# A change to a kernel

A Trainium2 kernel in Tile. Each change is traced through the code before it is run; then its result is given, and at the end why.

## The inputs

From the reference program:

~~~python
D_MODEL = 2048
BATCH = 1
SEQ = 256
DEPTH = 1
HEAD_DIM = 128
N_ATTN_HEADS = 8
ATTN_WIDTH = N_ATTN_HEADS * HEAD_DIM
MOBA_BLOCK = 256
MOBA_TOPK = 3
Q_CHUNK = 32
ROPE_THETA = 10000.0
SSM_WIDTH = D_MODEL // 2
SSM_GROUP = 16
SSM_GROUPS = SSM_WIDTH // SSM_GROUP
SSM_STATE = 64
FFN_HIDDEN = 5632
CONV_WIDTH = 3
N_BRANCHES = 2
N_MOD = 6
IN_WIDTH = 3 * ATTN_WIDTH + SSM_WIDTH + N_BRANCHES * D_MODEL
EPS = 1e-6
NEG_INF = -1e30
kernel_name = 'moba_s5_gated_hybrid_block'
~~~

The reference program's inputs, by name, type and shape:

~~~text
x: float32 [1, 256, 2048]
c: float32 [1, 2048]
positions: int32 [1, 256]
w_mod: float32 [1, 2048, 12288]
b_mod: float32 [1, 12288]
norm1_g: float32 [1, 2048]
w_in: float32 [1, 2048, 8192]
q_norm_g: float32 [1, 128]
k_norm_g: float32 [1, 128]
ssm_lambda_re: float32 [1, 64, 64]
ssm_lambda_im: float32 [1, 64, 64]
ssm_log_dt: float32 [1, 64]
ssm_b_re: float32 [1, 64, 64, 16]
ssm_b_im: float32 [1, 64, 64, 16]
ssm_c_re: float32 [1, 64, 16, 64]
ssm_c_im: float32 [1, 64, 16, 64]
ssm_d: float32 [1, 1024]
w_glu: float32 [1, 1024, 1024]
b_glu: float32 [1, 1024]
w_attn_br: float32 [1, 1024, 2048]
w_ssm_br: float32 [1, 1024, 2048]
w_out: float32 [1, 2048, 2048]
norm2_g: float32 [1, 2048]
w_up: float32 [1, 2048, 11264]
conv_w: float32 [1, 3, 11264]
conv_b: float32 [1, 11264]
w_down: float32 [1, 5632, 2048]
~~~

## The kernel

This version passes the check below.

~~~python
import math
from contextlib import ExitStack
import numpy as np
import concourse.bass as bass
import concourse.tile as tile
from concourse import mybir
from concourse._compat import with_exitstack
F32 = mybir.dt.float32
F32R = mybir.dt.float32r
BF16 = mybir.dt.bfloat16
I32 = mybir.dt.int32
AF = mybir.ActivationFunctionType
ALU = mybir.AluOpType
AX = mybir.AxisListType
PSUM = bass.MemoryType.PSUM
D = 2048
S = 256
H = 8
DH = 128
HID = 5632
EPS = 1e-6
NEG = -2.0 ** 100
RND = 12582912.0
def _parts(value, bits, n):
    out = []
    for i in range(n - 1):
        e = math.floor(math.log2(abs(value))) + 1
        q = 2.0 ** (e - bits)
        p = math.floor(value / q) * q
        out.append(p)
        value -= p
    out.append(float(np.float32(value)))
    return out
@with_exitstack
def block_kernel(ctx: ExitStack, tc: tile.TileContext, I, out):
    nc = tc.nc
    V, A, PE, DMA = nc.vector, nc.scalar, nc.tensor, nc.sync
    const = ctx.enter_context(tc.tile_pool(name="const", bufs=1))
    wp = ctx.enter_context(tc.tile_pool(name="wp", bufs=1))
    act = ctx.enter_context(tc.tile_pool(name="act", bufs=1))
    sm = ctx.enter_context(tc.tile_pool(name="sm", bufs=2))
    ps = ctx.enter_context(tc.tile_pool(name="ps", bufs=1, space=PSUM))
    def mm_tile(shape, name):
        return ps.tile(shape, F32, name=name, tag="mm", bufs=2)
    def bu_tile(shape, name):
        return ps.tile(shape, F32, name=name, tag="bu", bufs=1)
    def py_tile(shape, name):
        return ps.tile(shape, F32, name=name, tag="py", bufs=1)
    def m1_tile(shape, name):
        return ps.tile(shape, F32, name=name, tag="m1", bufs=1)
    def e8(name, dt=F32, shape=(128, 8, 256)):
        return act.tile(list(shape), dt, name=name, tag="e8", bufs=5)
    def pair(kind, c, name, dt=F32R):
        return act.tile([128, 2, 256], dt, name=name, tag=f"{kind}{c}", bufs=1)
    def pairs(kind, c0, n, name):
        tiles = [pair(kind, c, name) for c in range(c0, c0 + n)]
        return lambda k: tiles[k // 2][:, k % 2]
    def head(name, dt=F32):
        return act.tile([128, 256], dt, name=name, tag="head", bufs=16)
    def w4(name, shape, dt=F32):
        if int(np.prod(shape[1:])) > 512:
            return post.tile(list(shape), dt, name=name, tag="w8", bufs=2)
        return sm.tile(list(shape), dt, name=name, tag="w4", bufs=2)
    def wsrc(w, kb, c0):
        return w[kb, c0 // 512]
    CHUNKS = (2, 2, 4, 4, 4)
    EARLY = (2, 1, 1, 1, 1)
    RAW, MRAW, WB, RB = 5, 4, 3, 2
    FIRST = 2
    LATE = 6
    X_AT = (12, 17, 26, 30)
    R_SET, R_SCAN, R_SCAN2, R_QK, R_ATT = 0.9, 0.95, 1.6, 2.0, 2.2
    R_LAST, R_GAP, R_PAP, R_GLU, R_PPP, R_OUT, R_FFN = 1.0, 1.3, 1.3, 0.6, 0.4, 0.9, 0.34
    plan = []
    loaded = []
    place = {"load": 0}
    ring = {"w": lambda: wp.tile([128, 2, 512], F32, name="raw", tag="raw", bufs=RAW)}
    room = {"w": RAW, "mod": MRAW}
    held = {"w": 0, "mod": 0}
    def ring_of(i):
        return "mod" if plan[i][0] == "m" and "mod" in ring else "w"
    def load_next():
        kind, src, _ = plan[place["load"]]
        r = ring_of(place["load"])
        held[r] += 1
        raw = ring[r]()
        if r == "mod" and "lo" in place:
            V.tensor_copy(raw[:, 0, 0:1], place["lo"][:, 0, 0:1].bitcast(F32))
        flat = raw.rearrange("p a b -> p (a b)")
        DMA.dma_start(flat, src)
        loaded.append((raw, r))
        place["load"] += 1
    behind = {}
    def after(inst, earlier):
        tc.add_manual_dep(inst.ins, earlier.ins.name,
                          mybir.DependencyInfo(mybir.DependencyClass.NoSync, mybir.DependencyReason.DATA),
                          reason="order")
    def follow(inst):
        if "mod" in behind:
            after(inst, behind.pop("mod"))
    def unload(i):
        held[loaded[i][1]] -= 1
        loaded[i] = None
    def load_ahead():
        while place["load"] < len(plan):
            r = ring_of(place["load"])
            if held[r] >= room[r]:
                break
            load_next()
    def load_until(i):
        while place["load"] <= i and place["load"] < len(plan):
            load_next()
    bg = []
    agenda = {}
    clock = {"step": 0}
    def later(n, fn):
        agenda.setdefault(clock["step"] + n, []).append(fn)
    def spread(g, rate, first=False):
        bg.insert(0 if first else len(bg), [g, rate, 0.0])
    def run_bg():
        for entry in list(bg):
            entry[2] += entry[1]
            while entry[2] >= 1.0:
                entry[2] -= 1.0
                if next(entry[0], None) is None:
                    bg.remove(entry)
                    break
    def take_back(g):
        bg[:] = [entry for entry in bg if entry[0] is not g]
    def drain(g):
        for _ in g:
            pass
        take_back(g)
    hi_lo = {}
    def split_hi(i):
        hi = wp.tile([128, 2, 512], F32R, name="whi", tag="whi", bufs=WB)
        A.copy(hi, loaded[i][0])
        hi_lo[i] = [hi, None]
    def split_lo(i):
        lo = wp.tile([128, 2, 512], F32R, name="wlo", tag="wlo", bufs=WB)
        V.tensor_sub(lo, loaded[i][0], hi_lo[i][0].bitcast(F32))
        hi_lo[i][1] = lo
        place["lo"] = lo
        unload(i)
    weights = []
    done = {"plan": 0, "hi": 0}
    def add_weights(src, fn):
        weights.append(len(plan))
        plan.append(("w", src, fn))
    def add_mod(src, fn):
        plan.append(("m", src, fn))
    def split_ahead(n):
        while done["hi"] <= n + WB - 1 and done["hi"] < len(weights):
            load_until(weights[done["hi"]])
            split_hi(weights[done["hi"]])
            split_lo(weights[done["hi"]])
            done["hi"] += 1
    def go(end=None):
        while done["plan"] < (len(plan) if end is None else end):
            i = done["plan"]
            kind, _, fn = plan[i]
            if kind == "m":
                load_until(i)
                load_ahead()
                fn(loaded[i][0])
                unload(i)
                done["plan"] += 1
                continue
            split_ahead(weights.index(i, max(0, done["hi"] - 4)))
            load_ahead()
            fn(*hi_lo.pop(i))
            for f in agenda.pop(clock["step"], []):
                f()
            run_bg()
            clock["step"] += 1
            done["plan"] += 1
    def flush():
        while agenda:
            clock["step"] = min(agenda)
            for f in agenda.pop(clock["step"]):
                f()
    def chan_block(name, w, c0, kbs, act_hi, act_lo, post, k0=0, w0=None, seed=None, groups=None):
        st = {}
        def step(u, hi, lo):
            if u == 0:
                if groups:
                    st["m"] = []
                    for make, ms in zip((mm_tile, bu_tile, py_tile), groups):
                        part = make([128, len(ms), 256], name)
                        st["m"] += [part[:, i] for i in range(len(ms))]
                else:
                    st["p"] = mm_tile([128, 4, 256], name)
                    st["m"] = [st["p"][:, m] for m in range(4)]
                if seed is not None:
                    src = seed()
                    if isinstance(src, list):
                        for m in range(4):
                            A.copy(st["m"][m], src[m])
                    else:
                        A.copy(st["p"].rearrange("p a b -> p (a b)"), src)
            p = st["m"]
            starts = [ms[0] for ms in groups] if groups else (0, 2)
            for m in range(4):
                ms = slice(128 * m, 128 * m + 128)
                for k in range(2):
                    kk = k0 + 2 * u + k
                    first = u == 0 and k == 0 and seed is None
                    follow(PE.matmul(p[m], hi[:, k, ms], act_hi(kk), start=first and m in starts,
                                     stop=False, skip_group_check=True))
                    PE.matmul(p[m], hi[:, k, ms], act_lo(kk), start=False, stop=False,
                              skip_group_check=True)
                    PE.matmul(p[m], lo[:, k, ms], act_hi(kk), start=False,
                              stop=u == kbs - 1 and k == 1, skip_group_check=True)
                for ms in groups if groups and u == kbs - 1 else ():
                    if ms[-1] == m:
                        post(p, ms)
            if u == kbs - 1 and not groups:
                later(1, lambda: post(st["p"]))
        for u in range(kbs):
            add_weights(wsrc(w, (w0 if w0 is not None else k0 // 2) + u, c0),
                        lambda hi, lo, u=u: step(u, hi, lo))
    def tok_block(name, w, c0, kbs, act_hi, act_lo, post, k0=0, seed=None):
        st = {}
        def step(u, hi, lo):
            if u == 0:
                st["p"] = mm_tile([128, 2, 512], name)
                if seed is not None:
                    A.copy(st["p"], seed())
            p = st["p"]
            for k in range(2):
                kk = k0 + 2 * u + k
                for t in range(2):
                    ts = slice(128 * t, 128 * t + 128)
                    follow(PE.matmul(p[:, t], act_hi(kk)[:, ts], hi[:, k],
                                     start=u == 0 and k == 0 and seed is None, stop=False,
                                     skip_group_check=True))
                    PE.matmul(p[:, t], act_hi(kk)[:, ts], lo[:, k], start=False, stop=False,
                              skip_group_check=True)
                    PE.matmul(p[:, t], act_lo(kk)[:, ts], hi[:, k], start=False,
                              stop=(u == kbs - 1 and k == 1), skip_group_check=True)
            if u == kbs - 1:
                later(1, lambda: post(p))
        for u in range(kbs):
            add_weights(wsrc(w, k0 // 2 + u, c0), lambda hi, lo, u=u: step(u, hi, lo))
    G = nc.gpsimd
    p0 = const.tile([128, 272], F32, name="p0")
    p1 = const.tile([128, 496], F32, name="p1")
    HI, LO = [None] * 8, [None] * 8
    h_hi = lambda k: HI[k // 2][:, k % 2]
    h_lo = lambda k: LO[k // 2][:, k % 2]
    scr = e8("scr", shape=(128, 2048))
    used = [0]
    def take(*shape, dt=F32):
        size = int(np.prod(shape))
        a = scr[:, used[0]:used[0] + size]
        used[0] += size
        assert used[0] <= 2048
        a = a if dt == F32 else a.bitcast(dt)
        if len(shape) == 2:
            a = a.rearrange("p (a b) -> p a b", b=shape[1])
        return a
    A.dma_start(p0, I["p0"])
    xT = [pair("lo", c, "xT", F32) for c in range(8)]
    for c in range(8):
        DMA.dma_start(xT[c].rearrange("p a n -> p (a n)"), I["xT"][c])
    cpad = const.tile([128, 16, 32], F32, name="cpad")
    G.memset(cpad, 0.0)
    ones = const.tile([128, 128], F32, name="ones")
    G.memset(ones, 1.0)
    p2 = take(416)
    norm1_g, norm2_g, b_mod, ident = p0[:, 16:32], p0[:, 32:48], p0[:, 48:144], p0[:, 144:272]
    ssm_d, b_glu, conv_b = p1[:, 0:8], p1[:, 8:16], p1[:, 16:104]
    conv_w, mask = p1[:, 104:368].rearrange("p (i n) -> p i n", i=3), p1[:, 368:496]
    ident_b = const.tile([128, 128], BF16, name="ident_b")
    mask_b = const.tile([128, 128], BF16, name="mask_b")
    A.activation(cpad[:, :, 0], p0[:, 0:16], AF.Silu)
    def rsqrt(y, v, t):
        V.tensor_scalar(y.bitcast(I32), v.bitcast(I32), -0.5, 1597463007.0, op0=ALU.mult, op1=ALU.add)
        for _ in range(3):
            V.scalar_tensor_tensor(t, y, -0.5, y, op0=ALU.mult, op1=ALU.mult)
            V.tensor_mul(t, t, v)
            V.scalar_tensor_tensor(y, t, 1.5, y, op0=ALU.add, op1=ALU.mult)
    two_pi = 2.0 * math.pi
    def reduce_2pi(x, k):
        for period, parts in ((two_pi * 8192.0, _parts(two_pi * 8192.0, 8, 6)),
                              (two_pi, _parts(two_pi, 10, 4)),
                              (two_pi, _parts(two_pi, 10, 4))):
            V.tensor_scalar(k, x, 1.0 / period, RND, op0=ALU.mult, op1=ALU.add)
            V.tensor_scalar(k, k, RND, None, op0=ALU.subtract)
            for c in parts:
                V.scalar_tensor_tensor(x, k, -c, x, op0=ALU.mult, op1=ALU.add)
            yield 1
        V.tensor_scalar(x, x, math.pi, -math.pi, op0=ALU.min, op1=ALU.max)
    def sincos(s, c, x, k):
        V.scalar_tensor_tensor(k, x, -1.0, x, op0=ALU.mult, op1=ALU.max)
        V.tensor_scalar(k, k, -1.0, math.pi / 2, op0=ALU.mult, op1=ALU.add)
        A.activation(s, x, AF.Sin)
        A.activation(c, k, AF.Sin)
    def exp_exact(y, x, k, r, ki):
        V.tensor_scalar(x, x, 88.72, -100.0, op0=ALU.min, op1=ALU.max)
        V.tensor_scalar(k, x, 1.0 / math.log(2.0), RND, op0=ALU.mult, op1=ALU.add)
        V.tensor_scalar(k, k, RND, None, op0=ALU.subtract)
        l1, l2 = _parts(math.log(2.0), 16, 2)
        V.scalar_tensor_tensor(r, k, -l1, x, op0=ALU.mult, op1=ALU.add)
        V.scalar_tensor_tensor(r, k, -l2, r, op0=ALU.mult, op1=ALU.add)
        yield 1
        V.tensor_scalar(y, r, 1.0 / 40320.0, None, op0=ALU.mult)
        for i in range(7, 0, -1):
            V.scalar_tensor_tensor(y, y, 1.0 / math.factorial(i), r, op0=ALU.add, op1=ALU.mult)
        yield 1
        V.tensor_scalar(y, y, 1.0, None, op0=ALU.add)
        V.tensor_scalar(k, k, 126.0, 0.0, op0=ALU.add, op1=ALU.max)
        V.tensor_scalar(ki, k, 8388608.0, None, op0=ALU.mult)
        V.tensor_mul(y, y, ki.bitcast(F32))
        V.tensor_scalar(y, y, 2.0, None, op0=ALU.mult)
    def mod_block(part, k0, nk, finish, ps_tile, lag=0):
        st = {}
        n = 128 * nk
        per = 1024 // n
        def step(kb, raw):
            if kb == 0:
                st["p"] = ps_tile([128, n], "modp")
            raw = raw.rearrange("p a b -> p (a b)").rearrange("p (k n) -> p k n", n=n)
            for i in range(per):
                k = per * kb + i
                r0 = 32 * (k % 4)
                mm = PE.matmul(st["p"][r0:r0 + 32], cpad[:, k], raw[:, i], start=k < 4, stop=k >= 12,
                               tile_position=(0, r0))
                if "mod" in behind:
                    after(mm, behind["mod"])
                behind["mod"] = mm
            if kb == 16 // per - 1:
                rows = sm.tile([128, n], F32, name="rows", tag="rows", bufs=RB)
                A.copy(rows, st["p"])
                if lag:
                    later(lag, lambda: finish(rows))
                else:
                    finish(rows)
        at = 32 * (0, 1, 3, 4).index(part) + 8 * (k0 // 4) + 2 * (k0 % 4)
        parts = [(I["w_m"][at + kb], lambda raw, kb=kb: step(kb, raw)) for kb in range(16 // per)]
        size = max(1, 4 // per)
        return [parts[i:i + size] for i in range(0, len(parts), size)]
    def cols_of(rows, part, k0, nk, dst):
        p = m1_tile([128, nk, 128], "modt")
        for m in range(nk):
            PE.transpose(p[:, m], rows[:, 128 * m:128 * m + 128], ident)
        V.tensor_reduce(dst[:, k0:k0 + nk], p[:, :, 0:128:32], axis=AX.X, op=ALU.add)
        V.tensor_add(dst[:, k0:k0 + nk], dst[:, k0:k0 + nk], b_mod[:, 16 * part + k0:16 * part + k0 + nk])
    def gate_block(part, k0, nk, cb, dst):
        st = {}
        base = 16 * (part // 5)
        def step(k, half, raw):
            flat = raw.rearrange("p a b -> p (a b)")
            if k == 0 and half == 0:
                st["s"] = sm.tile([128, nk, 2], F32, name="gsum", tag="gsum")
                V.tensor_copy(st["s"].rearrange("p a b -> p (a b)"), rb[:, 0:2 * nk])
            sums = st["s"]
            V.scalar_tensor_tensor(flat, flat, 1.0, cb[:, 1024 * half:1024 * half + 1024], op0=ALU.mult,
                                   op1=ALU.mult, accum_out=sums[:, k, half:half + 1])
            if k == nk - 1 and half == 1:
                ks = slice(k0, k0 + nk)
                V.tensor_add(dst[:, ks], sums[:, :, 0], sums[:, :, 1])
                V.tensor_add(dst[:, ks], dst[:, ks], b_mod[:, 16 * part + k0:16 * part + k0 + nk])
        return [[(I["w_g"][base + k0 + k, half], lambda raw, k=k, half=half: step(k, half, raw))]
                for k in range(nk) for half in range(2)]
    def silu_rows(pool):
        cb = pool.tile([128, 2048], F32, name="cb")
        G.dma_start(cb, I["c"].to_broadcast([128, 2048]))
        A.activation(cb, cb, AF.Silu)
        return cb
    sh1 = const.tile([128, 16], F32, name="sh1")
    a1 = const.tile([128, 16], F32, name="a1")
    sh2 = const.tile([128, 16], F32, name="sh2")
    a2 = const.tile([128, 16], F32, name="a2")
    g1 = const.tile([128, 16], F32, name="g1")
    g2 = const.tile([128, 16], F32, name="g2")
    def scale_cols(dst, g, k0, nk):
        s = slice(k0, k0 + nk)
        V.scalar_tensor_tensor(dst[:, s], dst[:, s], 1.0, g[:, s], op0=ALU.add, op1=ALU.mult)
    rb = const.tile([128, 256], F32, name="rb")
    def squares(st, ks, src, lag=0):
        if ks[0] == 0:
            st["p"] = py_tile([128, 256], "sqs")
        sq = w4("sq", (128, len(ks), 256))
        A.activation(sq, src, AF.Square)
        def add():
            for i, k in enumerate(ks):
                r0 = 32 * (k % 4)
                PE.matmul(st["p"][r0:r0 + 32], ones[:, 0:32], sq[:, i], start=k < 4, stop=k >= 12,
                          tile_position=(0, r0))
        if lag:
            later(lag, add)
        else:
            add()
    def norm_rows(st, after=None):
        v2 = sm.tile([128, 2], F32, name="v2", tag="v2", bufs=1)
        r2 = sm.tile([128, 2], F32, name="r2", tag="r2", bufs=1)
        t2 = sm.tile([128, 2], F32, name="t2", tag="t2", bufs=1)
        sqs = w4("sqs", (128, 256))
        V.tensor_copy(sqs, st["p"])
        pv = py_tile([128, 2], "pv")
        for t in range(2):
            PE.matmul(pv[:, t:t + 1], sqs[:, 128 * t:128 * t + 128], ones[:, 0:1], start=True, stop=True)
        V.tensor_scalar(v2, pv, 1.0 / (32 * D), EPS, op0=ALU.mult, op1=ALU.add)
        rsqrt(r2, v2, t2)
        pr = py_tile([128, 256], "pr")
        dg = w4("dg", (128, 2, 128))
        if after is not None:
            V.tensor_copy(dg[:, 0, 0:1], after)
        for t in range(2):
            V.tensor_scalar(dg[:, t], ident, r2[:, t:t + 1], None, op0=ALU.mult)
            PE.matmul(pr[:, 128 * t:128 * t + 128], ones, dg[:, t], start=True, stop=True)
        V.tensor_copy(rb, pr)
    def modulate(c, src, a, sh):
        t = w4("t", (128, 2, 256))
        for i in range(2):
            k = 2 * c + i
            V.scalar_tensor_tensor(t[:, i], src[:, i], a[:, k:k + 1], rb, op0=ALU.mult, op1=ALU.mult)
        HI[c], LO[c] = pair("hi", c, "hi"), pair("lo", c, "lo")
        for i in range(2):
            k = 2 * c + i
            A.activation(HI[c][:, i], t[:, i], AF.Identity, bias=sh[:, k:k + 1])
            V.scalar_tensor_tensor(LO[c][:, i], t[:, i], sh[:, k:k + 1], HI[c][:, i].bitcast(F32),
                                   op0=ALU.add, op1=ALU.subtract)
    def make_h(k0, nk):
        for c in range(k0 // 2, (k0 + nk) // 2):
            modulate(c, xT[c], a1, sh1)
    def mod1(k0, nk):
        def sc(rows):
            cols_of(rows, 1, k0, nk, a1)
            scale_cols(a1, norm1_g, k0, nk)
            place["a1"] = k0
        def sh(rows):
            cols_of(rows, 0, k0, nk, sh1)
            make_h(k0, nk)
        return mod_block(1, k0, nk, sc, m1_tile) + mod_block(0, k0, nk, sh, bu_tile)
    ssm_ctx = ExitStack()
    sp = ssm_ctx.enter_context(tc.tile_pool(name="ssm", bufs=1))
    Z = {}
    def s4(name, shape=(128, 2, 2, 256)):
        return sp.tile(list(shape), F32, name=name, tag="s4", bufs=6)
    def setup():
        def hold(elem):
            V.tensor_copy(elem, a1[:, place["a1"]:place["a1"] + 1])
        pos_i = take(2, dt=I32)
        G.dma_start(pos_i, I["positions"])
        V.tensor_copy(p2[:, 0:1], rb[:, 0:1])
        G.dma_start(p2, I["p2"])
        lr, li, ld = p2[:, 0:32], p2[:, 32:64], p2[:, 64:96]
        gq = p2[:, 96:352].rearrange("p (i n) -> p i n", i=2)
        inv = p2[:, 352:416]
        mag = sp.tile([128, 32], F32, name="z_mag")
        Z["mag"] = mag
        x, k, cos, sin, t, cre, cim, den = (take(32) for _ in range(8))
        ki = take(32, dt=I32)
        pos = take(2)
        ang, kk = take(2, 64), take(2, 64)
        cs = [take(2, 64) for i in range(2)]
        bt = s4("bt", (128, 2, 16, 32))
        b12 = s4("b12", (128, 2, 16, 32))
        Z["cre"] = sp.tile([128, 8, 128], F32, name="z_c0")
        Z["cim"] = sp.tile([128, 8, 128], F32, name="z_c1")
        hold(bt[:, 0, 0, 0:1])
        G.dma_start(bt, I["ssm_b"])
        yield 1
        while place["a1"] == 0:
            yield 1
        hold(pos[:, 0:1])
        V.tensor_copy(pos, pos_i)
        for h in range(2):
            V.tensor_scalar(ang[:, h], inv, pos[:, h:h + 1], None, op0=ALU.mult)
        yield 1
        yield from reduce_2pi(ang, kk)
        yield 1
        hold(cre[:, 0:1])
        V.tensor_copy(cre, ld)
        yield from exp_exact(den, cre, k, t, ki)
        V.tensor_mul(x, lr, den)
        V.tensor_mul(cos, li, den)
        yield 1
        yield from exp_exact(mag, x, k, t, ki)
        yield 1
        yield from reduce_2pi(cos, k)
        V.tensor_copy(x, cos)
        yield 1
        sincos(cs[0], cs[1], ang, kk)
        sincos(sin, cos, x, k)
        V.tensor_mul(den, lr, lr)
        V.tensor_mul(t, li, li)
        V.tensor_add(den, den, t)
        V.reciprocal(den, den)
        yield 1
        V.tensor_mul(x, mag, cos)
        V.tensor_scalar(x, x, 1.0, None, op0=ALU.subtract)
        V.tensor_mul(k, mag, sin)
        yield 1
        V.tensor_mul(cre, x, lr)
        V.tensor_mul(t, k, li)
        V.tensor_add(cre, cre, t)
        V.tensor_mul(cre, cre, den)
        V.tensor_mul(cim, k, lr)
        V.tensor_mul(t, x, li)
        V.tensor_sub(cim, cim, t)
        V.tensor_mul(cim, cim, den)
        yield 1
        for i in range(2):
            ta = const.tile([128, 2, 128], F32, name=f"ta{i}")
            tb = const.tile([128, 2, 128], F32, name=f"tb{i}")
            ga = gq[:, i:i + 1, 0:64].to_broadcast([128, 2, 64])
            gb = gq[:, i:i + 1, 64:128].to_broadcast([128, 2, 64])
            V.tensor_mul(ta[:, :, 0:64], cs[1], ga)
            V.tensor_mul(ta[:, :, 64:128], cs[1], gb)
            V.scalar_tensor_tensor(tb[:, :, 0:64], cs[0], -1.0, gb, op0=ALU.mult, op1=ALU.mult)
            V.tensor_mul(tb[:, :, 64:128], cs[0], ga)
            Z["tab", i] = (ta, tb)
            yield 1
        pw = take(2, 32)
        tw = [take(32, 8), take(32, 8)]
        def square():
            t0, t1 = tw[0][:, :, 0], tw[1][:, :, 0]
            V.tensor_mul(t0, pw[:, 0], pw[:, 0])
            V.tensor_mul(t1, pw[:, 1], pw[:, 1])
            V.scalar_tensor_tensor(pw[:, 1], pw[:, 0], 2.0, pw[:, 1], op0=ALU.mult, op1=ALU.mult)
            V.tensor_sub(pw[:, 0], t0, t1)
        def table(c, s):
            V.memset(c[:, :, 0], 1.0)
            V.memset(s[:, :, 0], 0.0)
            n = 1
            while n < 16:
                t0, t1 = tw[0][:, :, 0:n], tw[1][:, :, 0:n]
                bc = pw[:, 0, :, None].to_broadcast([128, 32, n])
                bs = pw[:, 1, :, None].to_broadcast([128, 32, n])
                V.tensor_mul(t0, c[:, :, 0:n], bc)
                V.tensor_mul(t1, s[:, :, 0:n], bs)
                V.tensor_sub(c[:, :, n:2 * n], t0, t1)
                yield 1
                V.tensor_mul(t0, c[:, :, 0:n], bs)
                V.tensor_mul(t1, s[:, :, 0:n], bc)
                V.tensor_add(s[:, :, n:2 * n], t0, t1)
                square()
                n *= 2
                yield 1
        for n in ("rc", "rs", "ns", "gc", "gs"):
            Z[n] = sp.tile([128, 32, 16], F32, name="z_" + n)
        Z["m16"] = sp.tile([128, 32], F32, name="z_m16")
        hold(pw[:, 0, 0:1])
        V.tensor_copy(pw[:, 0], cos)
        V.tensor_copy(pw[:, 1], sin)
        yield from table(Z["rc"], Z["rs"])
        hold(Z["gc"][:, 0, 1:2])
        yield from table(Z["gc"], Z["gs"])
        V.tensor_scalar(Z["ns"], Z["rs"], -1.0, None, op0=ALU.mult)
        m16 = Z["m16"]
        V.tensor_mul(m16, mag, mag)
        for _ in range(3):
            V.tensor_mul(m16, m16, m16)
        yield 1
        for dst, n in ((p1, "p1"), (Z["cre"], "c_re"), (Z["cim"], "c_im")):
            hold(dst[:, 0, 0:1] if n != "p1" else dst[:, 0:1])
            G.dma_start(dst, I[n])
        A.copy(ident_b, ident)
        A.copy(mask_b, mask)
        crb = cre[:, None, :].to_broadcast([128, 16, 32])
        cib = cim[:, None, :].to_broadcast([128, 16, 32])
        Z["b"] = []
        bx2 = [s4("bx", (128, 32, 2, 16)) for i in range(2)]
        for bx in bx2:
            G.memset(bx, 0.0)
        hold(b12[:, 0, 0, 0:1])
        for i in range(2):
            b1, b2 = b12[:, 0], b12[:, 1]
            V.tensor_mul(b1, bt[:, i], crb)
            V.tensor_mul(b2, bt[:, 1 - i], cib)
            if i == 0:
                V.tensor_sub(b1, b1, b2)
            else:
                V.tensor_add(b1, b1, b2)
            bx = bx2[i]
            for g in range(2):
                gs = slice(64 * g, 64 * g + 64)
                V.tensor_scalar(bx[gs, :, g], b1[gs].rearrange("p h t -> p t h"), 1.0 - 2.0 * i, None,
                                op0=ALU.mult)
            yield 1
        for i in range(2):
            dst = sp.tile([128, 8, 128], F32, name=f"z_b{i}")
            for q in range(2):
                p = py_tile([128, 4, 128], "bxp")
                for m in range(4):
                    t = 4 * (4 * q + m)
                    PE.transpose(p[:, m], bx2[i][:, t:t + 4].rearrange("p a b c -> p (a b c)"), ident)
                A.copy(dst[:, 4 * q:4 * q + 4], p)
                yield 1
            Z["b"].append(dst)
    def ssm_scan(u):
        st = {}
        kept = {}
        def enter(n):
            ct, b = divmod(n, 2)
            st["bu"] = bu_tile([128, 2, 2, 256], "bu")
            for t in range(2):
                r0 = 64 * b + 32 * t
                for i in range(2):
                    PE.matmul(st["bu"][:, t, i], Z["b"][i][r0:r0 + 32, ct], u[r0:r0 + 32, ct],
                              start=True, stop=True, tile_position=(r0, 0))
        def leave(ct):
            st["py"] = py = py_tile([128, 256], "py")
            for j, (cn, half, i) in enumerate((("cre", 0, 0), ("cre", 1, 1), ("cim", 1, 0), ("cim", 0, 1))):
                for b in range(2):
                    for t in range(2):
                        r0 = 64 * b + 32 * t
                        PE.matmul(py[r0:r0 + 32], Z[cn][:, ct, r0:r0 + 32], kept[2 * ct + b][half][:, t, i],
                                  start=j == 0, stop=j == 3, tile_position=(0, r0))
        def finish(ct):
            V.scalar_tensor_tensor(u[:, ct], u[:, ct], ssm_d[:, ct:ct + 1], st["py"],
                                   op0=ALU.mult, op1=ALU.add)
            A.activation(u[:, ct], u[:, ct], AF.Gelu_apprx_tanh)
        four = lambda a: a.rearrange("p t i (c s) -> p t (i c) s", s=16)
        flat = lambda a: a.rearrange("p t i n -> p (t i n)")
        half = lambda a, i: a[:, :, i].rearrange("p t (c s) -> p t c s", s=16)
        ends = lambda a: a.rearrange("p t i (c s) -> p i t c s", s=16)
        dec = sp.tile([128, 1024], F32, name="dec")
        dec4 = dec.rearrange("p (t r s) -> p t r s", t=2, s=16)
        G.memset(dec, 0.0)
        enter(0)
        yield 1
        for n in range(16):
            tt = slice(2 * n, 2 * n + 2)
            bu = st["bu"]
            w, x = kept[n] = [s4("w"), s4("x")]
            A.copy(dec4[:, :, :, 1:16], Z["mag"][:, tt, None, None].to_broadcast([128, 2, 32, 15]))
            full = lambda a: Z[a][:, tt, None, :].to_broadcast([128, 2, 32, 16])
            tab = lambda a: Z[a][:, tt, None, :].to_broadcast([128, 2, 16, 16])
            def scan(dst):
                V.tensor_tensor_scan(flat(dst), dec, flat(w), 0.0, op0=ALU.mult, op1=ALU.add)
            V.tensor_mul(four(w), four(bu), full("rc"))
            V.tensor_mul(half(x, 0), half(bu, 1), tab("ns"))
            V.tensor_mul(half(x, 1), half(bu, 0), tab("rs"))
            yield 1
            if n and n % 2 == 0:
                leave(n // 2 - 1)
            if n < 15:
                enter(n + 1)
            V.tensor_add(w, w, x)
            yield 1
            scan(x)
            e = ends(x)[:, :, :, :, 15]
            f1, f2, f3 = (sp.tile([128, 2, 2, 16], F32, name="f" + k, tag="f" + k, bufs=1) for k in "123")
            g = lambda a: Z[a][:, None, tt, :].to_broadcast([128, 2, 2, 16])
            V.tensor_mul(f1, e, g("gc"))
            V.tensor_mul(f2, e, g("gs"))
            V.tensor_sub(f1[:, 0], f1[:, 0], f2[:, 1])
            V.tensor_add(f1[:, 1], f1[:, 1], f2[:, 0])
            for t in range(2):
                m16 = Z["m16"][:, 2 * n + t:2 * n + t + 1].to_broadcast([128, 16])
                for i in range(2):
                    V.tensor_tensor_scan(f2[:, i, t], m16, f1[:, i, t], 0.0, op0=ALU.mult, op1=ALU.add)
            yield 1
            V.tensor_mul(f2, f2, Z["mag"][:, None, tt, None].to_broadcast([128, 2, 2, 16]))
            gm = lambda a: Z[a][:, None, tt, 1:16].to_broadcast([128, 2, 2, 15])
            V.tensor_mul(f1[:, :, :, 0:15], f2[:, :, :, 0:15], gm("gc"))
            V.tensor_mul(f3[:, :, :, 0:15], f2[:, :, :, 0:15], gm("gs"))
            V.tensor_add(f1[:, 0, :, 0:15], f1[:, 0, :, 0:15], f3[:, 1, :, 0:15])
            V.tensor_sub(f1[:, 1, :, 0:15], f1[:, 1, :, 0:15], f3[:, 0, :, 0:15])
            w0 = ends(w)[:, :, :, 1:16, 0]
            V.tensor_add(w0, w0, f1[:, :, :, 0:15])
            if n and n % 2 == 0:
                finish(n // 2 - 1)
            yield 1
            scan(w)
            yield 1
            V.tensor_mul(half(x, 0), half(w, 0), tab("ns"))
            V.tensor_mul(half(x, 1), half(w, 1), tab("rs"))
            V.tensor_mul(four(w), four(w), full("rc"))
            yield 1
        yield 1
        leave(7)
        yield 1
        finish(7)
    rq = sm.tile([128, 2, 8], F32, name="rq", tag="rq", bufs=1)
    def qk_finish(raw, i, dst):
        ta, tb = Z["tab", i]
        s16 = sm.tile([128, 2, 8], F32, name="s16", tag="s16", bufs=1)
        r16 = rq if i == 0 else sm.tile([128, 2, 8], F32, name="r16", tag="r16", bufs=1)
        t16 = sm.tile([128, 2, 8], F32, name="t16", tag="t16", bufs=1)
        r4 = raw.rearrange("p t (h d) -> p t h d", d=128)
        junk = w4("junk", (128, 128))
        for t in range(2):
            for h in range(8):
                A.activation(junk, r4[:, t, h], AF.Square, accum_out=s16[:, t, h:h + 1])
        yield 1
        V.tensor_scalar(s16, s16, 1.0 / DH, EPS, op0=ALU.mult, op1=ALU.add)
        rsqrt(r16, s16, t16)
        if i == 0:
            V.tensor_scalar(rq, rq, DH ** -0.5, None, op0=ALU.mult)
        yield 1
        lo, hi = slice(0, 64), slice(64, 128)
        for b in range(2):
            bt = lambda a, s: a[:, :, None, s].to_broadcast([128, 2, 2, s.stop - s.start])
            for hs in (slice(4 * b, 4 * b + 2), slice(4 * b + 2, 4 * b + 4)):
                qb = w4("qb", (128, 2, 2, 128))
                V.tensor_mul(qb[:, :, :, lo], r4[:, :, hs, hi], bt(tb, lo))
                V.tensor_mul(qb[:, :, :, hi], r4[:, :, hs, lo], bt(tb, hi))
                V.tensor_mul(r4[:, :, hs], r4[:, :, hs], bt(ta, slice(0, 128)))
                V.tensor_add(r4[:, :, hs], r4[:, :, hs], qb)
                yield 1
            if i == 1:
                for t in range(2):
                    for h in range(4 * b, 4 * b + 4):
                        A.activation(r4[:, t, h], r4[:, t, h], AF.Copy, scale=r16[:, t, h:h + 1])
            yield 1
            for c in range(2):
                pt = m1_tile([128, 2, 256], "qt")
                for h in range(2):
                    for t in range(2):
                        PE.transpose(pt[:, h, 128 * t:128 * t + 128], r4[:, t, 4 * b + 2 * c + h], ident)
                for h in range(2):
                    dst.append(head("qkT"))
                    A.copy(dst[-1], pt[:, h])
                yield 1
    def attention(qT, kT, v, ya):
        cut = (slice(0, 128), slice(128, 384))
        for h in range(H):
            sc = m1_tile([128, 384], "sc")
            PE.matmul(sc[:, 0:128], qT[h][:, 0:128], kT[h][:, 0:128], start=True, stop=False)
            PE.matmul(sc[:, 0:128], ident_b, mask_b, start=False, stop=True)
            PE.matmul(sc[:, 128:384], qT[h][:, 128:256], kT[h], start=True, stop=False)
            PE.matmul(sc[:, 256:384], ident_b, mask_b, start=False, stop=True)
            yield 1
            e = w4("e", (128, 384))
            mx = sm.tile([128, 2], F32, name="mx", tag="mx")
            l = sm.tile([128, 2], F32, name="l", tag="l")
            for t in range(2):
                V.tensor_reduce(mx[:, t:t + 1], sc[:, cut[t]], axis=AX.X, op=ALU.max)
            V.scalar_tensor_tensor(mx, mx, -1.0, rq[:, :, h], op0=ALU.mult, op1=ALU.mult)
            for t in range(2):
                A.activation(e[:, cut[t]], sc[:, cut[t]], AF.Exp, bias=mx[:, t:t + 1],
                             scale=rq[:, t, h:h + 1], accum_out=l[:, t:t + 1])
            yield 1
            V.reciprocal(l, l)
            for t in range(2):
                A.activation(e[:, cut[t]], e[:, cut[t]], AF.Copy, scale=l[:, t:t + 1])
            yield 1
            yield 1
            pt = m1_tile([128, 384], "pt")
            for i in range(3):
                PE.transpose(pt[:, 128 * i:128 * i + 128], e[:, 128 * i:128 * i + 128], ident)
            et = w4("et", (128, 384))
            A.copy(et, pt)
            yield 1
            yield 1
            po = m1_tile([128, 256], "po")
            hs = slice(128 * h, 128 * h + 128)
            PE.matmul(po, v[:, 0, hs], et[:, 0:256], start=True, stop=False)
            PE.matmul(po[:, 128:256], v[:, 1, hs], et[:, 256:384], start=False, stop=True)
            ya[0].append(head("yhi", F32R))
            ya[1].append(head("ylo", F32R))
            A.copy(ya[0][h], po)
            V.tensor_sub(ya[1][h], po, ya[0][h].bitcast(F32))
            yield 1
            yield 1
    mods = []
    def with_mods(add, n):
        before, wb = len(plan), len(weights)
        add()
        items = plan[before:]
        del plan[before:]
        del weights[wb:]
        for item in items:
            weights.append(len(plan))
            plan.append(item)
            place["mod"] = place.get("mod", 0.0) + n
            while mods and place["mod"] >= len(mods[0]):
                place["mod"] -= len(mods[0])
                next_mod()
            if not mods:
                place["mod"] = min(place["mod"], 1.0)
    def next_mod():
        for part in mods.pop(0):
            add_mod(*part)
    def all_mods():
        while mods:
            next_mod()
    def parts_of(units):
        return sum(len(unit) for unit in units)
    chunks, k0 = [], 0
    for nk in CHUNKS:
        chunks.append((k0, nk))
        k0 += nk
    m0 = mod1(*chunks[0])
    mods += m0[:len(m0) // 2]
    all_mods()
    go()
    st1 = {}
    for q in range(8):
        squares(st1, range(2 * q, 2 * q + 2), xT[q])
    norm_rows(st1, a1[:, 0:1])
    mods += m0[len(m0) // 2:]
    all_mods()
    go()
    set_gen = setup()
    spread(set_gen, R_SET)
    w_in = I["w_in"]
    accs = {}
    sums = {}
    def part(key, b):
        if key == "u":
            return accs[key][:, 1024 * b:1024 * b + 1024]
        return accs[key].rearrange("p (t n) -> p t n", t=2)[:, :, 512 * b:512 * b + 512]
    def gather(key, b, c, p, seeded):
        if c == 0 and b == 0:
            accs[key] = e8(key, shape=(128, 2048))
        if key == "u":
            p = p.rearrange("p a b -> p (a b)")
        if c == 0 or seeded:
            A.copy(part(key, b), p)
        else:
            V.tensor_add(part(key, b), part(key, b), p)
        if c == len(CHUNKS) - 1 and b == 1:
            finished(key)
    gens = {}
    def finished(key):
        if key == "u":
            uT = accs["u"].rearrange("p (c n) -> p c n", c=8)
            gens["uT"] = uT
            gens["scan"] = ssm_scan(uT)
            spread(gens["scan"], R_SCAN)
        if key == "k":
            gens["kT"] = []
            gens["kf"] = qk_finish(accs["k"].rearrange("p (t n) -> p t n", t=2), 1, gens["kT"])
            spread(gens["kf"], R_QK, True)
        if key == "q":
            drain(gens["kf"])
            gens["qT"] = []
            gens["qf"] = qk_finish(accs["q"].rearrange("p (t n) -> p t n", t=2), 0, gens["qT"])
            spread(gens["qf"], R_QK, True)
        if key == "v":
            def attn():
                yield from gens["qf"]
                gens["ya"] = [[], []]
                yield from attention(gens["qT"], gens["kT"], accs["v"].rearrange("p (t n) -> p t n", t=2),
                                     gens["ya"])
            take_back(gens["qf"])
            gens["attn"] = attn()
            spread(gens["attn"], R_ATT, True)
    def mod2(j):
        lag = int(j < 3)
        def sc(rows):
            cols_of(rows, 4, 4 * j, 4, a2)
            scale_cols(a2, norm2_g, 4 * j, 4)
        return (mod_block(4, 4 * j, 4, sc, m1_tile, lag)
                + mod_block(3, 4 * j, 4, lambda rows: cols_of(rows, 3, 4 * j, 4, sh2),
                            m1_tile if j < 3 else bu_tile, lag))
    sig_s = [None, None]
    def sig_post(b, p):
        if b % 2 == 0:
            sig_s[b // 2] = e8("sig_s")
        A.activation(sig_s[b // 2][:, 4 * (b % 2):4 * (b % 2) + 4], p, AF.Sigmoid)
    def keep(b, p):
        if b not in sums:
            sums[b] = [head("gsum") for m in range(4)]
        for m in range(4):
            A.copy(sums[b][m], p[:, m])
    cols = {"u": 3072, "k": 1024, "q": 0, "v": 2048}
    last = len(chunks) - 1
    for c, (k0, nk) in enumerate(chunks):
        place["mod"] = 0.0
        if c < last:
            mods += mod1(*chunks[c + 1])
            rate = parts_of(mods) / (4 * nk - 2.0 + nk // 2 * EARLY[c])
        else:
            drain(set_gen)
            mods += mod2(0)
            rate = R_LAST
        for key in "ukgqv" if c == last else "ukqvg":
            for b in range(2 if key != "g" else EARLY[c]):
                def add():
                    if key == "g":
                        chan_block("gep", w_in, 6144 + 512 * b, nk // 2, h_hi, h_lo,
                                   lambda p, b=b, c=c: sig_post(b, p) if c == last else keep(b, p), k0=k0,
                                   seed=(lambda b=b: sums[b]) if c else None)
                        return
                    seeded = c > 0
                    (chan_block if key == "u" else tok_block)(
                        key + "p", w_in, cols[key] + 512 * b, nk // 2, h_hi, h_lo,
                        lambda p, key=key, b=b, c=c: gather(key, b, c, p, seeded), k0=k0,
                        seed=(lambda key=key, b=b: part(key, b)) if seeded else None)
                with_mods(add, rate)
        all_mods()
        go()
    mA = [None, None]
    place["mod"] = 0.0
    for j in range(1, 4):
        mods += mod2(j)
    late = mods[len(mods) - LATE:]
    del mods[len(mods) - LATE:]
    w_a, w_s, w_glu = I["w_attn_br"], I["w_ssm_br"], I["w_glu"]
    def ga_post(b, p):
        if b % 2 == 0:
            mA[b // 2] = e8("mA")
        A.activation(mA[b // 2][:, 4 * (b % 2):4 * (b % 2) + 4], p, AF.Sigmoid)
    def pa_post(b, p):
        ms = slice(4 * (b % 2), 4 * (b % 2) + 4)
        V.tensor_mul(mA[b // 2][:, ms], mA[b // 2][:, ms], p)
    split = {}
    def two_parts(names, k, src):
        A.copy(split[names[0]](k), src)
        V.tensor_sub(split[names[1]](k), src, split[names[0]](k).bitcast(F32))
    uT = gens["uT"]
    for b in range(EARLY[last], 4):
        d = sum(nk for nk, n in zip(CHUNKS, EARLY) if b < n)
        chan_block("gsp", w_in, 6144 + 512 * b, 8 - d // 2, h_hi, h_lo, lambda p, b=b: sig_post(b, p), k0=d,
                   seed=(lambda b=b: sums[b]) if d else None)
    go()
    for entry in bg:
        if entry[0] is gens["scan"]:
            entry[1] = R_SCAN2
    for b in range(4):
        with_mods(lambda: chan_block("gap", w_in, 4096 + 512 * b, 8, h_hi, h_lo, lambda p, b=b: ga_post(b, p)),
                  R_GAP if b else 0.0)
        go()
    drain(gens["attn"])
    ya = gens["ya"]
    for b in range(4):
        with_mods(lambda: chan_block("pap", w_a, 512 * b, 4, lambda k: ya[0][k], lambda k: ya[1][k],
                                     lambda p, b=b: pa_post(b, p)), R_PAP)
        go()
    flush()
    drain(gens["scan"])
    split["yh"], split["yl"] = pairs("hi", 0, 4, "yh"), pairs("hi", 4, 4, "yl")
    for ct in range(8):
        two_parts(("yh", "yl"), ct, uT[:, ct])
    ssm_ctx.close()
    post = ctx.enter_context(tc.tile_pool(name="post", bufs=1))
    ring["mod"] = lambda: post.tile([128, 2, 512], F32, name="mraw", tag="mraw", bufs=MRAW)
    split["sh"], split["sl"] = pairs("lo", 0, 4, "ysh"), pairs("lo", 4, 4, "ysl")
    cb = silu_rows(post)
    def glu_post(b, p):
        sg4 = w4("sg", (128, 4, 256))
        for m in range(4):
            ct = 4 * b + m
            sg = sg4[:, m]
            A.activation(sg, p[:, m], AF.Sigmoid, bias=b_glu[:, ct:ct + 1])
            V.tensor_mul(sg, sg, uT[:, ct])
            two_parts(("sh", "sl"), ct, sg)
    rest, mods[:] = list(mods), []
    parts = [m for j in range(4) for m in gate_block(2, 4 * j, 4, cb, g1)]
    while parts or rest:
        mods += parts[:4] + rest[:1]
        parts, rest = parts[4:], rest[1:]
    merged = {}
    def pp_post(b, p):
        if b == 0:
            merged["h0"], merged["l0"] = pairs("hi", 0, 4, "mh"), pairs("hi", 4, 4, "ml")
        if b == 2:
            merged["h1"], merged["l1"] = e8("mh", F32R), e8("ml", F32R)
        ms = slice(4 * (b % 2), 4 * (b % 2) + 4)
        t = w4("mt", (128, 4, 256))
        V.tensor_mul(t, p, sig_s[b // 2][:, ms])
        V.tensor_add(t, t, mA[b // 2][:, ms])
        for m in range(4) if b < 2 else ():
            split.update(mh=merged["h0"], ml=merged["l0"])
            two_parts(("mh", "ml"), 4 * b + m, t[:, m])
        if b >= 2:
            A.copy(merged["h1"][:, ms], t)
            V.tensor_sub(merged["l1"][:, ms], t, merged["h1"][:, ms].bitcast(F32))
    m_hi = lambda k: merged["h0"](k) if k < 8 else merged["h1"][:, k - 8]
    m_lo = lambda k: merged["l0"](k) if k < 8 else merged["l1"][:, k - 8]
    x2 = []
    def load_x(i):
        if i % 2 == 0:
            x2.append(e8("x2"))
        s = slice(4 * (i % 2), 4 * (i % 2) + 4)
        G.dma_start(x2[i // 2][:, s].rearrange("p (c a) n -> p c (a n)", a=2),
                    I["xT"][2 * i:2 * i + 2].rearrange("c p n -> p c n"))
    for b in range(2):
        with_mods(lambda: chan_block("glup", w_glu, 512 * b, 4, split["yh"], split["yl"],
                                     lambda p, b=b: glu_post(b, p)), R_GLU)
    for b in range(4):
        with_mods(lambda: chan_block("ppp", w_s, 512 * b, 4, split["sh"], split["sl"],
                                     lambda p, b=b: pp_post(b, p)), R_PPP)
    base = clock["step"]
    for i, n in enumerate(X_AT):
        agenda.setdefault(base + n, []).append(lambda i=i: load_x(i))
    go()
    st2 = {}
    def out_post(b, p, ms=(0, 1, 2, 3)):
        for m in ms:
            k = 4 * b + m
            V.scalar_tensor_tensor(x2[k // 8][:, k % 8], p[m] if len(ms) < 4 else p[:, m], g1[:, k:k + 1],
                                   x2[k // 8][:, k % 8], op0=ALU.mult, op1=ALU.add)
        k = 4 * b + ms[0]
        squares(st2, range(k, k + len(ms)), x2[k // 8][:, k % 8:k % 8 + len(ms)], 2 if len(ms) == 4 else 0)
    for b in range(4):
        with_mods(lambda: chan_block("outp", I["w_out"], 512 * b, 8, m_hi, m_lo,
                                     lambda p, ms=(0, 1, 2, 3), b=b: out_post(b, p, ms),
                                     groups=((0, 1), (2, 3)) if b == 3 else None), R_OUT)
        go()
    all_mods()
    go()
    flush()
    norm_rows(st2)
    mods += late
    all_mods()
    go()
    w_up, w_down = I["w_up"], I["w_down"]
    for j in range(4):
        mods += gate_block(5, 4 * j, 4, cb, g2)
    def conv(p, dst, m, ct):
        A.activation(dst, p[:, m], AF.Identity, bias=conv_b[:, ct:ct + 1], scale=conv_w[:, 2, ct:ct + 1])
        V.scalar_tensor_tensor(dst[:, 1:256], p[:, m, 0:255], conv_w[:, 1, ct:ct + 1], dst[:, 1:256],
                               op0=ALU.mult, op1=ALU.add)
        V.scalar_tensor_tensor(dst[:, 2:256], p[:, m, 0:254], conv_w[:, 0, ct:ct + 1], dst[:, 2:256],
                               op0=ALU.mult, op1=ALU.add)
    gates, gx = {}, {}
    def gate_post(j, p):
        gates[j] = post.tile([128, 4, 256], F32, name="gate", tag="gate", bufs=2)
        for m in range(4):
            conv(p, gates[j][:, m], m, 44 + 4 * j + m)
            A.activation(gates[j][:, m], gates[j][:, m], AF.Silu)
    def val_post(j, n, p):
        val = post.tile([128, 4, 256], F32, name="val", tag="val", bufs=1)
        if n in (3, 4):
            rows = [[head("gh", F32R), head("gl", F32R)] for m in range(4)]
            gx[j] = lambda i, m: rows[m][i]
        else:
            g = e8("g", F32R, (128, 2, 4, 256)) if n < 3 else post.tile([128, 2, 4, 256], F32R, name="g", tag="g")
            gx[j] = lambda i, m: g[:, i, m]
        for m in range(4):
            conv(p, val[:, m], m, 4 * j + m)
            V.tensor_mul(val[:, m], val[:, m], gates[j][:, m])
            A.copy(gx[j](0, m), val[:, m])
            V.tensor_sub(gx[j](1, m), val[:, m], gx[j](0, m).bitcast(F32))
    osrc = out.rearrange("(k p) n -> p k n", p=128)
    def down_post(hf, b, p, ms=(0, 1, 2, 3)):
        for m in ms:
            k = 4 * b + m
            xk = x2[k // 8][:, k % 8]
            V.scalar_tensor_tensor(xk, p[m] if len(ms) < 4 else p[:, m], g2[:, k:k + 1], xk,
                                   op0=ALU.mult, op1=ALU.add)
        if hf == 1:
            k, n = 4 * b + ms[0], len(ms)
            DMA.dma_start(osrc[:, k:k + n], x2[k // 8][:, k % 8:k % 8 + n])
    def up_pair(j, n):
        with_mods(lambda: chan_block("gp", w_up, HID + 512 * j, 8, h_hi, h_lo, lambda p: gate_post(j, p)), R_FFN)
        with_mods(lambda: chan_block("vp", w_up, 512 * j, 8, h_hi, h_lo, lambda p: val_post(j, n, p)), R_FFN)
    up_pair(0, 0)
    split_ahead(done["hi"])
    def modulate2(cs):
        for c in cs:
            modulate(c, x2[c // 4][:, 2 * (c % 4):2 * (c % 4) + 2], a2, sh2)
            yield 1
    drain(modulate2(range(FIRST)))
    spread(modulate2(range(FIRST, 8)), 1.0, True)
    for hf, (j0, j1) in enumerate(((0, 6), (6, 11))):
        for j in range(max(j0, 1), j1):
            up_pair(j, j - j0)
        all_mods()
        for b in range(4):
            chan_block("dp", w_down, 512 * b, 2 * (j1 - j0),
                      lambda k: gx[k // 4](0, k % 4), lambda k: gx[k // 4](1, k % 4),
                      lambda p, ms=(0, 1, 2, 3), hf=hf, b=b: down_post(hf, b, p, ms), k0=4 * j0,
                      groups=((0, 1), (2,), (3,)) if hf == 1 and b == 3 else None)
    go()
    flush()
_WEIGHTS = ['w_in', 'w_glu', 'w_attn_br', 'w_ssm_br', 'w_out', 'w_up', 'w_down']
def arrange(inputs):
    a = {n: np.asarray(v) for n, v in inputs.items()}
    cols = lambda v: v.reshape(-1, 128).T
    states = lambda v: v.reshape(32, 128).T
    every = lambda v: np.broadcast_to(v.reshape(1, -1), (128, v.size))
    tri = np.where(np.arange(128)[None, :] <= np.arange(128)[:, None], 0.0, NEG)
    half = DH // 2
    inv = 10000.0 ** (-np.arange(half) / half)
    pack = lambda parts: np.ascontiguousarray(np.concatenate([p.astype(np.float32) for p in parts], axis=1))
    tiles = lambda w: w.reshape(w.shape[0] // 256, 2, 128, -1, 512).transpose(0, 3, 2, 1, 4)
    w_mod = a["w_mod"][0].reshape(D, 6, D)
    w_m = []
    for part in (0, 1, 3, 4):
        w = w_mod[:, part]
        t = tiles(w).swapaxes(0, 1).reshape(4, 8, 128, 1024)
        if part < 2:
            pairs = w[:, 0:512].reshape(4, 4, 128, 2, 256).transpose(3, 0, 2, 1, 4)
            t = np.concatenate([pairs.reshape(1, 8, 128, 1024), t[1:]])
        w_m.append(t.reshape(32, 128, 1024))
    c_pad = []
    for n in ("ssm_c_re", "ssm_c_im"):
        c = a[n].reshape(8, 8, 16, 64)
        z = np.zeros((2, 64, 8, 8, 16), np.float32)
        for d in range(2):
            z[d, :, :, d::2] = c[:, d::2].transpose(3, 0, 1, 2)
        c_pad.append(z.reshape(128, 8, 128))
    b = np.stack([a[n].reshape(32, 2, 64, 16) for n in ("ssm_b_re", "ssm_b_im")])
    given = {
        "xT": a["x"].reshape(S, 8, 2, 128).transpose(1, 3, 2, 0).reshape(8, 128, 512),
        "c": a["c"],
        "positions": a["positions"].reshape(2, 128).T,
        "w_m": np.concatenate(w_m),
        "w_g": np.concatenate([w_mod[:, 2].T, w_mod[:, 5].T]).reshape(32, 128, 2, 1024).swapaxes(1, 2),
        "p0": pack([cols(a["c"]), cols(a["norm1_g"]), cols(a["norm2_g"]), cols(a["b_mod"]), np.eye(128)]),
        "p1": pack([cols(a["ssm_d"]), cols(a["b_glu"]), cols(a["conv_b"]),
                    *(cols(a["conv_w"][0, i]) for i in range(3)), tri]),
        "p2": pack([states(a["ssm_lambda_re"]), states(a["ssm_lambda_im"]),
                    np.repeat(a["ssm_log_dt"].reshape(32, 2), 64, axis=1).T,
                    every(a["q_norm_g"]), every(a["k_norm_g"]), every(inv)]),
        "ssm_b": b.transpose(2, 3, 0, 4, 1).reshape(128, 2, 16, 32),
        "c_re": c_pad[0],
        "c_im": c_pad[1],
    }
    for n in _WEIGHTS:
        w = a[n][0]
        given[n] = tiles(w).reshape(w.shape[0] // 256, w.shape[1] // 512, 128, 1024)
    return {n: np.ascontiguousarray(v) for n, v in given.items()}
def kernel(**inputs):
    import concourse.bacc as _bacc
    from concourse.bass_utils import run_bass_kernel_spmd as _run
    nc = _bacc.Bacc("TRN2", target_bir_lowering=False, num_devices=1)
    arrays, aps = {}, {}
    for name, a in arrange(inputs).items():
        arrays[f"in_{name}_dram"] = a
        aps[name] = nc.dram_tensor(f"in_{name}_dram", a.shape, mybir.dt.from_np(a.dtype),
                                   kind="ExternalInput").ap()
    out = nc.dram_tensor("out_0_dram", (D, S), F32, kind="ExternalOutput").ap()
    with tile.TileContext(nc) as tc:
        block_kernel(tc, aps, out)
    r = _run(nc, [arrays], core_ids=[0])
    return np.ascontiguousarray(r.results[0]["out_0_dram"].T).reshape(1, S, D)
~~~

## The check

Each version is built for the chip and then run in the instruction-level simulator with its race detector on. The run must end, and the outputs must be finite and agree with the reference within bounds. A version can fail by a data race, a semaphore race, a deadlock, NaN or inf, wrong values, a read of memory that it has not written, or a refusal by the build. The simulator fills memory that was never written with NaN and refuses most reads of bytes that still belong to an earlier tile. Tile gives a tile its slot at its first write; tiles of one tag take their slots in the order in which the code first writes them, while other ready work may be reordered; a deadlock over slots is found when the kernel is built. The race detector takes semaphore waits and drains, with what follows from them, as order. Queue order serves between TensorE's matmuls and transposes, except in the row-tile case below; on another engine it does not order a compute instruction's write after an earlier compute instruction's read, whatever the distance. It also counts as data races, when nothing orders them, two engines on one PSUM bank and 32-partition quadrant, reads included; two matmuls from different row tiles of one tiling mode into one bank and quadrant; and two Pool instructions in which different Q7 cores both read or both write the same 16 partitions, the cores being counted from each operand's start partition. A wait on an engine's compute instruction covers its earlier compute instructions. Most reads of SBUF or PSUM bytes last written under another tensor's name are refused, padding included.

## Change 1, to the kernel above

~~~diff
--- before.py
+++ after.py
@@ -67,7 +67,7 @@
     EARLY = (2, 1, 1, 1, 1)
     RAW, MRAW, WB, RB = 5, 4, 3, 2
     FIRST = 2
-    LATE = 6
+    LATE = 4
     X_AT = (12, 17, 26, 30)
     R_SET, R_SCAN, R_SCAN2, R_QK, R_ATT = 0.9, 0.95, 1.6, 2.0, 2.2
     R_LAST, R_GAP, R_PAP, R_GLU, R_PPP, R_OUT, R_FFN = 1.0, 1.3, 1.3, 0.6, 0.4, 0.9, 0.34
~~~

### Trace

1. The diff has one hunk: `LATE = 6` becomes `LATE = 4`. It moves the cut in `late = mods[len(mods) - LATE:]`. Affected: the order of `plan`, PSUM tag `m1`, tag `rows`, the `raw` and `mraw` rings, and the write time of `a2[:, 12:16]`. No shape or buffer count changes.

2. Which units move? `mod_block(4, 12, 4, ...)` has n = 512, per = 2, 16 // 2 = 8 parts and size = 2, so 4 units. `mod2(j)` gives 8 units. `all_mods()` leaves `mods` empty before `for j in range(1, 4)`, so the list holds 24. Before, the last 6 were part 4 units 2 and 3 plus part 3 units 0 to 3. Now they are the 4 units of part 3, j = 3. The cut falls between two accumulations, and w_m indices are fixed in `parts`, so no data block shifts.

3. Where do the 20 remaining units land? Gap b = 0 adds nothing. Gap b = 1 to 3 adds 24 x 1.3 = 31.2, which emits 15 units of cost 2. Pap items reach 32.5, 33.8, 35.1, 36.4, then 37.7, 39.0, 40.3. Unit 16 follows item 1, unit 17 item 3, unit 18 item 4, unit 19 item 6, unit 20 item 7. All are out within pap b = 1. `rest` is empty in both versions, and `place["mod"]` is clamped to 1.0 afterwards, so the later `gate_block` placement is unchanged. Mods do not advance `clock["step"]`, so agenda steps also stay.

4. Does the `raw` ring of 5 still suffice around units 19 and 20? At pap item 5, `split_ahead` splits and unloads the weights through item 7; two mods after item 6 stay held. `load_ahead` adds two mods after item 7 and the weight of item 8: 5 held, equal to `RAW`. Item 6 splits that last weight and gives a slot back; its mods run next. No forced load finds six holders.

5. Could tag `m1` (one buffer) form a slot cycle? The part 4, j = 3 `modp` is first written at unit 17 (kb 0). `drain(gens["attn"])` stands before pap, so every `sc`, `pt` and `po` comes earlier in code. Unit 16 has lag 1: its finish is queued two steps on and runs within item 3's step, before unit 17 writes. Thus the preceding `modt` is first written before this `modp`. Units 19 and 20 write the same tile up to kb 7, with `stop=k >= 12`. Then `A.copy(rows, st["p"])` reads it, and only afterwards is the new `modt` written. No other `m1` writer lies between. Formerly the tile stayed open until the late phase; now it closes sooner.

6. Does an order edge close a loop? `follow` puts the next pap matmul behind the last mod matmul. That mod matmul needs its DMA, `cpad`, and an m1 slot already held since unit 17. None of these depends on the following pap matmul. The finish transposes need `rows`, `ident` and the m1 slot, which is free once `A.copy(rows, st["p"])` has read `modp`, and no manual edge names them.

7. PSUM hazards: the mod matmuls use `tile_position=(0, r0)`, one row tile with four column tiles in separate quadrants. The Trainium skill's PSUM page says zero regions are per bank and quadrant, so each `start=k < 4` clears only its own quadrant. The pap accumulators are in `mm`, the scan's in `bu` and `py`; live tiles of different tags share no bank. The ACT copy and DVE reduction have tile dependencies.

8. Are `a2` and `sh2` complete before use? `cols_of(rows, 4, 12, 4, a2)` writes columns 12 to 15, and `scale_cols` rewrites them once. `a2` is a const tile without later slot reuse. Its reader is `modulate` in `modulate2`, traced after the late phase. `sh2[:, 12:16]` still comes from the late part 3 block.

9. Late phase: 8 parts instead of 12 go through `mraw`. kb = 0 of part 3 creates its own `bu` tile, so nothing starts in mid-accumulation. The third `groups` part of out b = 3 does not exist; its second is in `bu` and is read by `out_post` before. `load_next` reads `place["lo"]`, the newest `wlo` tile, whose slot no newer split has claimed. `rows` has two buffers and the finish is immediate.

10. Forecast: the riskiest new access is the earlier `modt` transpose into the single m1 slot during pap; `A.copy(rows, st["p"])`, with attention drained before, closes it. Ring occupancy peaks at exactly 5, and sums keep their order. No fault was found, so a pass is expected.

Verdict before the run: it passes the check (chance of passing: 95 in 100).

### Result

The version passed the check. It also gave the right result on a Trainium2 chip.

## Why change 1 passed

A near version deadlocked:

~~~text
DeadlockException: Deadlock detected!
Tile whi_8076 (needed by I-8077, InstTensorCopy from kernel.py::137) is waiting for a slot of tag 'whi' (without tag= or offset=, a tile's tag is its name) of pool 'wp' (bufs=3); all of that tag's slots are held by whi_8018, whi_8024, whi_8030.
Tile outp_8045 (needed by I-8058, InstMatmult from kernel.py::208) is waiting for a slot of tag 'bu' of pool 'ps' (bufs=1); all of that tag's slots are held by modp_6073.
[cut]
~~~

From that version to this one:

~~~diff
--- before.py
+++ after.py
@@ -68,5 +68,5 @@
     RAW, MRAW, WB, RB = 5, 4, 3, 2
     FIRST = 2
-    LATE = 2
+    LATE = 4
     X_AT = (12, 17, 26, 30)
     R_SET, R_SCAN, R_SCAN2, R_QK, R_ATT = 0.9, 0.95, 1.6, 2.0, 2.2
~~~

The delicate place is PSUM tag `bu`, which has `bufs=1`. In `mod2(3)` the part 3 block takes its accumulator from `bu_tile`, because `m1_tile if j < 3 else bu_tile` picks it. That tile stays held from its first matmul until `A.copy(rows, st["p"])` after kb 7. The last out block uses the same tag: `groups=((0, 1), (2, 3)) if b == 3` gives its second pair to `bu_tile`.

Part 3 for j = 3 is exactly 4 units. With `LATE = 4` all of them lie in `late`, and `mods += late` stands after the out blocks, `flush()` and `norm_rows(st2)`. So `outp` takes and frees `bu` before `modp` is written. Part 4, now finished in pap, is in `m1`, which no attention tile needs any more.

With `LATE = 2` the first two units of part 3 leave the late group. By count they are issued in pap b = 2, while kb 4 to 7 still wait behind the out blocks. The message shows this: `outp_8045` waits for `bu`, held by `modp_6073`. The blocked `whi_8076` is likely the other side: weights held for out matmuls that cannot run, with the late loads behind them. The rule, that a slot is free only after its tile's last use, here the read by `A.copy(rows, st["p"])`, agrees with the message and the code.

The trace in hindsight. Steps 2 and 9 decide it: "The cut falls between two accumulations", and kb = 0 of part 3 "creates its own `bu` tile" after `out_post` has read the out block's second group. The recount agrees elsewhere: 24 units, 15 after gap, the last at pap item 7, ring peak 5, and 8 late parts for 12.

Step 10 names the `m1` transpose as the riskiest access, whereas the near run shows that the narrow place is `bu`, closed only briefly in step 9. The pass settles the doubts about slots and the raw ring, and the chip run gave the right result.

To carry over. When a constant cuts a list of accumulation steps into an early and a late part, check that the cut falls on an accumulator's boundary, and which blocks issued between the parts take a slot of the same single-buffer tag.
